# A change to a kernel

A Trainium2 kernel in raw Bass. Each change is traced through the code before it is run; then its result is given, and at the end why.

## The inputs

From the reference program:

~~~python
D_MODEL = 2048
BATCH = 1
SEQ = 256
DEPTH = 1
CHUNK = 64
Q_BLOCK = 128
D_PLE = 256
EPS = 1e-6
POOL_WIDTH = D_MODEL // 2
POOL_WINDOWS = (2, 4, 8, 16)
POOL_GROUPS = len(POOL_WINDOWS)
POOL_GROUP_WIDTH = POOL_WIDTH // POOL_GROUPS
V_HEAD = 128
MLA_HEADS = (D_MODEL // 2) // V_HEAD
MLA_WIDTH = MLA_HEADS * V_HEAD
QK_NOPE = 128
QK_ROPE = 64
QK_HEAD = QK_NOPE + QK_ROPE
Q_LORA = 512
KV_LORA = 512
ROPE_THETA = 10000.0
MIX_WIDTH = POOL_WIDTH + MLA_WIDTH
IN_COLS = POOL_WIDTH + Q_LORA + KV_LORA + QK_ROPE
PEER_HEADS = 8
PEER_NKEYS = 128
PEER_EXPERTS = PEER_NKEYS * PEER_NKEYS
PEER_DKEY = 256
PEER_HALF = PEER_DKEY // 2
PEER_TOPK = 16
PEER_TOK_BLOCK = 128
N_ATT_HEADS = 8
HEAD_DIM = 128
ATT_WIDTH = N_ATT_HEADS * HEAD_DIM
MOBA_BLOCK = 256
MOBA_TOPK = 3
Q_CHUNK = 128
N_SGU_GROUPS = 8
SGU_GROUP_DIM = 128
SGU_WIDTH = N_SGU_GROUPS * SGU_GROUP_DIM
SGU_CHUNK = 128
IN_WIDTH = 4 * ATT_WIDTH + 3 * SGU_WIDTH + 2 * D_MODEL
NEG_INF = -1e30
def setup_inputs(seed=0):
    out = dict(first_inputs(seed))
    for name, value in second_inputs(seed + 1).items():
        if name != "x":
            out[name + "_2"] = value
    return out
def setup_inputs(seed=0):
    import zlib
    import numpy as np
    out = dict(_drawn_inputs(seed))
    spreads = {}
    factors = {'mix_norm_gain': 3.028,
     'q_lat_gain': 8.0,
     'kv_lat_gain': 6.671,
     'q_norm_gain': 8.0,
     'k_norm_gain': 7.377,
     'ple_norm_gain': 193.078,
     'norm_g_2': 8.0,
     'q_norm_g_2': 34.932,
     'k_norm_g_2': 90.876,
     'sgu_norm_g_2': 24.292,
     'b_spatial_2': 9.861,
     'ffn_norm_gain': 4.114}
    for name, (base, spread) in spreads.items():
        noise = np.random.default_rng([zlib.crc32(name.encode()), seed]).standard_normal(out[name].shape)
        drawn = base * np.exp(spread * noise) if base else spread * noise
        out[name] = __import__('jax').numpy.asarray(drawn.astype(out[name].dtype))
    for name, factor in factors.items():
        out[name] = (out[name] * factor).astype(out[name].dtype)
    return out
~~~

## The kernel

This version passes the check below. Parts that the changes do not touch are left out, as marked.

~~~python
from contextlib import ExitStack
import numpy as np
import concourse.bass as bass
from concourse import mybir
F32, F32R = mybir.dt.float32, mybir.dt.float32r
I32, U32 = mybir.dt.int32, mybir.dt.uint32
ALU, ACT = mybir.AluOpType, mybir.ActivationFunctionType
AX = mybir.AxisListType.X
S = 256
NT = 2
D = 2048
DK = 16
EPS = 1e-6
POOL_W, POOL_WINDOWS = 1024, (2, 4, 8, 16)
NH, QN, QR, LORA = 8, 128, 64, 512
# ... lines 16 to 19 left out
CW = 2048
NC = 512
RAW = 4
SPL = 2
GR = 8
UNITS = 16
LAG = 1
DIAGS = 8
TAIL = UNITS - LAG
# ... lines 29 to 43 stand in the diff
SLOT_OF = [slot_of_row(n) for n in range(len(ROW_ORDER))]
ROW_ROUND = [SLOT_OF[:n + 1].count(SLOT_OF[n]) for n in range(len(ROW_ORDER))]
# ... lines 46 to 48 left out
RSTD = 0
KEYS = 41
C_IN, C_ROPE, C_POOL, C_UQ, C_UKV, C_OUT, C_KEYS, C_PQ, C_PROJ, C_GATE, C_IN2, C_MERGE, C_OUT2, CHUNKS = (
# ... lines 52 to 63 stand in the diff
for _n, _w in (("mix", 16), ("ffn", 16), ("ple", 16), ("norm2", 16), ("pool_scale", 8), ("q_lat", 4), ("kv_lat", 4),
# ... lines 65 to 75 left out
SIGNALS = (
# ... lines 77 to 79 left out
    "pool_mm", "pool_hi", "pool_lo", "ypool_mm", "ypool_hi", "ypool_lo",
# ... lines 81 to 87 stand in the diff
    "pv2_mm", "pv2_out", "att_T", "att_hi", "att_lo", "ws_ok",
# ... lines 89 to 92 left out
def build(nc, x, cols, rows, positions, ffn_gain, pool_op, p_t, w_spatial_t, weights, expert_u, expert_v, out):
    with ExitStack() as ctx:
        def sb(name, shape, dt=F32):
            return ctx.enter_context(nc.sbuf_tensor(name, shape, dt))
        def placed():
            return -(-nc.sbuf_base // 32) * 32
        def over(name, base, at, shape, dt=F32R):
# ... lines 100 to 108 stand in the diff
        h = sb("h", [128, NT, D])
        W_at = placed()
        W = sb("W", [128, 20736])
        colv = sb("colv", [128, N_COLS])
        rowv = sb("rowv", [128, N_ROWS])
        ident = sb("ident", [128, 128])
        mask = sb("mask", [128, 2, 256])
        tmp = sb("tmp", [128, 1024])
        pos = sb("pos", [128, NT], I32)
        trig = sb("trig", [128, 2, NT, 32])
        st = sb("st", [128, 96])
        idx = sb("idx", [128, NT, 128], I32)
        gate = sb("gate", [128, NT, 128])
        act = sb("act", [128, NT, 128])
        ps = ctx.enter_context(nc.psum_tensor("ps", [128, 8, 512], F32))
# ... lines 124 to 139 left out
        def two(ap, g):
            return ap[:, 2 * g:2 * g + 2, :].rearrange("p k s -> p (k s)")
        xh = xT[:, 0, :].rearrange("p (k s) -> p k s", k=DK)
        xl = xT[:, 1, :].rearrange("p (k s) -> p k s", k=DK)
# ... lines 144 to 154 left out
        KH, KL = over("KH", W_at, 16384, [CW]), over("KL", W_at, 18432, [CW])
        ropeT = W[0:QR, 20480:20480 + S]
        xn = w(0, NT, D)
        ffn_row = W[:, 14336:14336 + D]
        qb = w(4096, NT, NC)
        qh, ql = over("qh", W_at, 6144, [4, S]), over("ql", W_at, 7168, [4, S])
        s0 = [W[:, 5120:5120 + NC], W[:, 5632:5632 + NC]]
        s1 = W[:, 12288:12288 + D]
        pTs = w(6144, 2, S)
# ... lines 164 to 170 stand in the diff
        sg = tmp[:, :].rearrange("p (t n) -> p t n", t=NT)
# ... lines 172 to 178 left out
        sTh, sTl = over("sTh", W_at, 0, [8, S]), over("sTl", W_at, 7 * AW, [8, S])
        def part2(t, s, n=1):
# ... lines 181 to 187 stand in the diff
            return sem[f"evac{b % 2}"], b // 2 + 1
# ... lines 189 to 205 left out
        two_heads = Topk(2, 0)
        one_head = Topk(1, 256)
        s_now = tmp[:, 0:256]
        def rows_used(eng, n):
            kind, unit, j = ROW_ORDER[n]
            if kind == "u":
                eng.wait_ge(sem["u_used"], 16 * unit + j + 1)
            else:
# ... lines 214 to 219 stand in the diff
            def load_x(part):
                cs = slice(part * NC, (part + 1) * NC)
                for t in range(NT):
                    sp.dma_start(h[:, t, cs], x[t * 128:(t + 1) * 128, cs]).then_inc(sem[f"load_x{part}"], 16)
            load_x(0)
            load_x(1)
            for c in range(CHUNKS):
# ... lines 227 to 229 left out
                if RAW_BEFORE[c] is not None:
# ... lines 231 to 237 stand in the diff
            g.wait_ge(sem["consts"], 1)
            g.affine_select(out=ident[:, :], in_=tmp[:, 0:128], compare_op=ALU.is_equal, fill=0.0, base=0,
# ... lines 240 to 244 left out
                            pattern=[[-1, 128]], channel_multiplier=1).then_inc(sem["consts"], 1)
# ... lines 246 to 262 stand in the diff
            g.affine_select(out=heads(wsT, 8), in_=heads(wsT, 8), compare_op=ALU.is_ge, fill=0.0, base=0,
                            pattern=[[0, 8], [1, 128]], channel_multiplier=-1).then_inc(sem["ws_ok"], 1)
        def tensor_program(pe):
            def matmul3(o, a, b, start, stop):
                pe.matmul(o, a[0], b[0], start=start, stop=False)
                pe.matmul(o, a[0], b[1], start=False, stop=False)
                return pe.matmul(o, a[1], b[0], start=False, stop=stop)
            def block_step(b, c, qn, n_q, q0=0, cols_n=NC, lhs=None, bank=None):
# ... lines 271 to 277 stand in the diff
                    cs = slice(k * cols_n, (k + 1) * cols_n)
                    return pe.matmul(ps[:, (banks_of(b) if bank is None else bank) + t, 0:cols_n], x[:, q0 + qn * 4 + k, s], w_[:, cs], start=start, stop=stop)
                pe.wait_ge(sem["hi_done"], c + 1)
# ... lines 281 to 284 left out
                m.then_inc(sem["hi_used"], 1)
                pe.wait_ge(sem["lo_done"], c + 1)
# ... lines 287 to 289 left out
                m.then_inc(sem["used"], 1)
# ... lines 291 to 300 left out
            def entry(e, part, src=h_of):
                for g in (2 * part, 2 * part + 1):
                    if g >= 4:
                        pe.wait_ge(sem["turned_lo"], 8 * e + g - 3)
                    turn(4 + g % 4, src, g, sem["turned"])
            def entry_ready(e, part):
                pe.wait_ge(sem["turned_lo"], 8 * e + 2 * part + 2)
# ... lines 308 to 352 left out
                    pe.wait_ge(sem["squared"], 2)
# ... lines 354 to 368 left out
            pe.wait_ge(sem["hi_done"], C_ROPE + 1)
# ... lines 370 to 373 left out
            m.then_inc(sem["hi_used"], 1)
            pe.wait_ge(sem["lo_done"], C_ROPE + 1)
            for k in range(DK):
                m = pe.matmul(rope_at, rlo[:, k * QR:(k + 1) * QR], xh[:, k, :], start=False, stop=(k == DK - 1))
            m.then_inc(sem["used"], 1)
# ... lines 379 to 381 left out
            pe.wait_ge(sem["lo_done"], C_POOL + 1)
# ... lines 383 to 389 left out
            pe.transpose(ps[:, 4, 0:128], ident[:, :], ident[:, :]).then_inc(sem["used"], 1)
# ... lines 391 to 455 left out
            for n in range(4):
                block_step(B_OUT + n, C_OUT + 8 + 2 * n, 0, 2, q0=8)
                if n:
                    pe.wait_ge(evac_of(B_OUT + n - 1)[0], evac_of(B_OUT + n - 1)[1])
                    entry(E_FFN, n - 1)
                block_step(B_OUT + n, C_OUT + 9 + 2 * n, 1, 2, q0=8)
# ... lines 462 to 484 stand in the diff
                            m = pe.transpose(ps[:, 2 + g, (2 * k + t) * 128:(2 * k + t + 1) * 128],
                                             qb[:, t, (2 * g + k) * 128:(2 * g + k + 1) * 128], ident[:, :])
                    m.then_inc(sem["query_T"], 1)
            def query_scores(n):
                pe.wait_ge(sem["query_lo"], 2 * n + 2)
                for t in range(NT):
                    for k in range(4):
                        s = slice(t * 128, (t + 1) * 128)
                        c = slice((4 * n + k) * 128, (4 * n + k + 1) * 128)
                        m = matmul3(ps[:, 2 + t, k * 128:(k + 1) * 128], (qh[:, k, s], ql[:, k, s]), (KH[:, c], KL[:, c]), start=True, stop=True)
                    m.then_inc(sem["query_mm"], 1)
# ... lines 496 to 502 stand in the diff
                for n in range(2):
                    b = B_PROJ + 2 * c + n
                    pe.wait_ge(evac_of(b - 2)[0], evac_of(b - 2)[1])
                    for t in range(NT):
                        for k in range(2):
                            cs = slice((n * 2 + k) * NC, (n * 2 + k + 1) * NC)
# ... lines 509 to 520 stand in the diff
                if unit == NH:
                    pe.wait_ge(evac_of(B_PROJ + 2)[0], evac_of(B_PROJ + 2)[1])
                    pe.wait_ge(evac_of(B_PROJ + 3)[0], evac_of(B_PROJ + 3)[1])
                for j in range(16):
# ... lines 525 to 527 left out
                    for b in banks:
                        last = UNITS - 1 if b < 2 else TAIL - 1
# ... lines 530 to 542 stand in the diff
            pe.wait_ge(sem["peer_in"], 8)
            entry(E_PLE, 1)
            for n in range(4):
                for qn in range(4):
# ... lines 547 to 551 left out
                    if n == 3 and qn in (1, 2, 3):
                        if qn == 1:
                            pe.wait_ge(sem["squared"], 6)
# ... lines 555 to 678 left out
        def scalar_program(a):
# ... lines 680 to 685 left out
                        a.wait_ge(sem["used"], SPLIT_BEFORE[c] + 1)
                    else:
                        a.wait_ge(sem["hi_used"], HI_USED[SPLIT_BEFORE[c]])
                        a.wait_ge(sem["lo_done"], SPLIT_BEFORE[c] + 1)
                a.activation(split_into(c)[0], raw[:, RAW_OF[c], :], ACT.Copy).then_inc(sem["hi_done"], 1)
            def entry(e, part, used):
                a.wait_ge(sem["used"], used)
# ... lines 693 to 702 left out
            def square_rows(e, t):
                if t == 0:
                    a.wait_ge(sem["turned_lo"], 8 * e + 8)
                if t:
                    a.wait_ge(sem["squared"], 2 * e + 1)
                a.activation(junk, h[:, t, :], ACT.Square, accum_out=st[:, RSTD + t:RSTD + t + 1]).then_inc(sem["squared"], 1)
            def root(n_mean, ap, mean, done):
                a.wait_ge(sem[mean], n_mean)
                a.activation(ap, ap, ACT.Sqrt).then_inc(sem[done], 1)
# ... lines 712 to 746 left out
            a.wait_ge(sem["used"], C_ROPE + 1)
# ... lines 748 to 800 left out
            a.wait_ge(sem["used"], C_OUT)
            for (dst, g, gain), n in zip(puts, (2, 4, 6, 8, 10, 12)):
                a.wait_ge(sem["head_T"], n)
                s = 1.0 if gain is None else colv[:, gain:gain + 1]
                a.activation(dst[:, g * 512:(g + 1) * 512], ps[:, 4 + g % 4, :], ACT.Copy, scale=s).then_inc(sem["head_put_a"], 1)
# ... lines 806 to 816 left out
            for k in range(0, NH, 2):
                a.wait_ge(sem["prob_T"], k + 1)
                a.activation(pT[:, k, :], ps[:, 4 + k % 4, 0:384], ACT.Copy).then_inc(sem["prob_put_a"], 1)
                if k == 2:
                    split(33)
            a.wait_ge(sem["used"], C_UKV + 4)
# ... lines 823 to 863 stand in the diff
                ap = gate[:, 0, 32 * k:32 * k + 32] if k < 4 else gate[:, 1, :]
                a.wait_ge(sem["gate_in"], k + 1)
                a.activation(ap, ap, ACT.Exp).then_inc(sem["gate_exp"], 1)
# ... lines 867 to 870 left out
            def proj_out(c):
                for n in range(2):
                    b = B_PROJ + 2 * c + n
                    a.wait_ge(*((sem["proj_mm"], c + 1) if n == 0 else (sem["used"], C_PROJ + c + 1)))
# ... lines 875 to 921 stand in the diff
                a.wait_ge(sem["used"], last + 1)
# ... lines 923 to 926 left out
                m.then_inc(evac_of(b)[0], 1)
            for n in range(4):
                for qn in range(4):
# ... lines 930 to 938 left out
                    if n == 0 and qn == 3:
                        root(3, st[:, RSTD:RSTD + NT], "mean_ok", "root_ok")
                        a.wait_ge(sem["rstd_ok"], 3)
# ... lines 942 to 998 left out
                    a.wait_ge(sem["rstd_ok"], 4)
# ... lines 1000 to 1043 left out
        def vector_program(v):
            steps = [0]
            def own(ins):
                ins.then_inc(sem["v_step"], 1)
                steps[0] += 1
                return steps[0]
            def settled(n=None):
                v.wait_ge(sem["v_step"], n or steps[0])
            def split(c):
                hi, lo = split_into(c)
                v.wait_ge(sem["hi_done"], c + 1)
                if c >= SPL and c != C_KEYS:
                    v.wait_ge(sem["used"], SPLIT_BEFORE[c] + 1)
                v.tensor_tensor(lo, raw[:, RAW_OF[c], :], hi.bitcast(F32), ALU.subtract).then_inc(sem["lo_done"], 1)
# ... lines 1058 to 1069 left out
            def row_rstd(e):
                ss = st[:, RSTD:RSTD + NT]
                v.wait_ge(sem["squared"], 2 * e + 2)
                v.tensor_scalar(ss, ss, 1.0 / D, EPS, ALU.mult, ALU.add).then_inc(sem["mean_ok"], 1)
                v.wait_ge(sem["root_ok"], e + 1)
                v.reciprocal(ss, ss).then_inc(sem["rstd_ok"], 1)
                v.wait_ge(sem["rstd_ok"], e + 1)
            def scaled_out(b, c, dst, scale, cols_n=NC):
                v.wait_ge(sem["used"], c + 1)
# ... lines 1079 to 1082 left out
                v.wait_ge(sem["used"], c + 1)
# ... lines 1084 to 1295 left out
            for g in range(NH // 2):
                v.wait_ge(sem["pv_hi"], g + 1)
                v.tensor_tensor(two(xl[:, 8:16, :], g), ps[:, 6 + g % 2, :], two(xh[:, 8:16, :], g).bitcast(F32),
                                ALU.subtract).then_inc(sem["pv_lo"], 1)
            for n in range(4):
                split(34 + 2 * n)
                if n:
                    entry(E_FFN, n - 1)
# ... lines 1304 to 1326 stand in the diff
                        lambda s_, o, i: v.max_index(i[:, 0:8], o[:, 0:8], s_),
# ... lines 1328 to 1335 left out
            def best_keys(tk, scores, best, best_f, between):
                top16([(scores[:, k, j, :], best[:, k, j, :], tk.best_u[:, k, j, :]) for k in range(tk.nh) for j in range(2)], between)
                settled()
                own(v.tensor_copy(best_f, tk.best_u))
# ... lines 1340 to 1369 left out
            def gates_in(t, cs):
                n = (cs.stop - cs.start) // 16
                g3 = heads(gate[:, t, cs], n)
                settled()
                own(v.tensor_copy(st[:, 72:72 + n].unsqueeze(2), g3[:, :, 0:1]))
                settled()
                v.tensor_tensor(g3, g3, per_head(st[:, 72:72 + n], n, 16), ALU.subtract).then_inc(sem["gate_in"], 1)
# ... lines 1377 to 1386 left out
            def unit_weights(unit):
                t, cs = unit // NH, slice(16 * (unit % NH), 16 * (unit % NH) + 16)
                v.wait_ge(sem["act_ok"], unit + 1)
                v.tensor_tensor(act[:, t, cs], act[:, t, cs], gate[:, t, cs], ALU.mult).then_inc(sem["w_ok"], 1)
            def dot(unit, j):
                t, n, c = unit // NH, ROW_AT["u", unit, j], 16 * (unit % NH) + j
                row_landed(v, n)
                slot = slots[SLOT_OF[n]]
                v.tensor_tensor_reduce(slot, slot, xn[:, t, :], 1.0, 0.0, ALU.mult, ALU.add, act[:, t, c:c + 1]).then_inc(sem["u_used"], 1)
            def peer_in(t, bank, b):
                cs = slice(b * NC, (b + 1) * NC)
# ... lines 1398 to 1439 stand in the diff
                best_keys(one_head, s1[:, n * 256:(n + 1) * 256].rearrange("p (h a b) -> p h a b", h=1, a=2),
                          best1v[:, n:n + 1], best1_fv[:, n:n + 1], nothing)
# ... lines 1442 to 1465 stand in the diff
                    if p == 7 and j == 6:
# ... lines 1467 to 1471 left out
            v.wait_ge(sem["v_used"], 16 * TAIL)
# ... lines 1473 to 1580 left out
                    v.wait_ge(sem["used"], c + 1)
# ... lines 1582 to 1586 left out
                    v.wait_ge(sem["used"], c + 1)
# ... lines 1588 to 1641 left out
def blocks_of(wt):
    K, N = wt.shape
    return wt.reshape(K // 512, 4, 128, N // NC, NC).transpose(3, 0, 2, 1, 4).reshape(-1, 128, CW)
def kernel(**inputs):
# ... lines 1646 to 1651 left out
    rope = np.zeros((128, CW), f32)
# ... lines 1653 to 1665 stand in the diff
    cols = np.concatenate([col(a["mix_norm_gain"]), col(a["ffn_norm_gain"]), col(a["ple_norm_gain"]), col(a["norm_g_2"]), col(a["pool_scale"]),
# ... lines 1667 to 1672 left out
    for g, win in enumerate(POOL_WINDOWS):
        for t in range(S):
            lo = max(0, t - win + 1)
# ... lines 1676 to 1690 left out
~~~

## The check

Each version is built for the chip and then run in the instruction-level simulator with its race detector on. The run must end, and the outputs must be finite and agree with the reference within bounds. A version can fail by a data race, a semaphore race, a deadlock, NaN or inf, wrong values, a read of memory that it has not written, or a refusal by the build. The simulator fills memory that was never written with NaN and refuses most reads of bytes that still belong to an earlier tile.

## Change 1, to the kernel above

~~~diff
--- before.py
+++ after.py
@@ -29,15 +29,17 @@
 ROW_ORDER = ([("u", unit, j) for unit in range(LAG) for j in range(16)]
              + [(kind, unit, j) for p in range(UNITS) for j in range(16) for kind, unit in (("u", p + LAG), ("v", p)) if unit < UNITS])
 ROW_AT = {what: n for n, what in enumerate(ROW_ORDER)}
-FEW_ROWS = 48
+FEW_ROWS = ROW_AT["u", 4, 0]
 LAST_ROWS = 16
-SCHEDULE = (["d", "", "", "d", "", "", "", "d", "", "d", "", "", ""],
-            ["rw", "r", "rd", "r", "rd", "r", "rd", "rr", "rd", "rr", "r", "rr", "r"],
-            ["rw", "r", "r", "ro", "r", "rs", "r", "rr", "r", "rr", "r", "rr", "r"],
-            ["rw", "r", "r", "ro", "r", "r", "r", "rr", "r", "rr", "r", "rr", "r"])
+SCHEDULE = {
+    "head": ["r", "r", "", "r", "", "r", "", "r", "", "r", "", "r", "r"],
+    1: ["r", "", "r", "", "r", "", "r", "r", "", "r", "r", "r", ""],
+    2: ["r", "rd", "r", "r", "rd", "r", "r", "rd", "r", "r", "rd", "r", "rr"],
+    3: ["r", "r", "r", "r", "r", "r", "r", "r", "r", "r", "r", "r", ""],
+}
 def slot_of_row(n):
     if n < FEW_ROWS:
-        return n % 4
+        return (0, 1, 2, 3, 8, 9)[n % 6]
     if n >= len(ROW_ORDER) - LAST_ROWS:
         return (0, 1, 4, 5, 6, 7)[n % 6]
     return n % GR
@@ -52,12 +54,14 @@
     0, 16, 17, 18, 21, 25, 41, 42, 58, 60, 76, 132, 180, 196)
 B_IN, B_ROPE, B_UQ, B_UKV, B_POOL, B_OUT, B_PQ, B_PROJ, B_GATE, B_IN2, B_MERGE, B_OUT2 = (
     0, 4, 5, 8, 12, 16, 20, 24, 28, 32, 46, 62)
-TWO_RAW = range(C_PQ + 6, C_GATE + 2)
+TWO_RAW = range(C_PQ + 4, C_GATE + 2)
+ONE_SPLIT = range(C_PQ + 4, C_PROJ)
 RAW_OF = [c % 2 if c in TWO_RAW else c % RAW for c in range(CHUNKS)]
 RAW_ROUND = [RAW_OF[:c + 1].count(RAW_OF[c]) for c in range(CHUNKS)]
 RAW_BEFORE = [max((b for b in range(c) if RAW_OF[b] == RAW_OF[c]), default=None) for c in range(CHUNKS)]
 OTHER_CHUNKS = (C_POOL, C_KEYS, C_PROJ, C_PROJ + 1)
-SPLIT_BEFORE = [c - 2 * SPL if c - SPL == C_KEYS else c - SPL for c in range(CHUNKS)]
+BUF_OF = [0 if c in ONE_SPLIT else c % SPL for c in range(CHUNKS)]
+SPLIT_BEFORE = [max((b for b in range(c) if BUF_OF[b] == BUF_OF[c] and b != C_KEYS), default=None) for c in range(CHUNKS)]
 HI_USED = [sum(b not in OTHER_CHUNKS for b in range(c + 1)) for c in range(CHUNKS)]
 E_MIX, E_FFN, E_PLE, E_NORM2, E_MERGED = range(5)
 COLS, _at = {}, 0
@@ -81,7 +85,7 @@
     "head_sq", "head_mean", "head_root", "heads_ok", "head_T", "head_put_v", "head_put_a",
     "score_mm", "score_masked", "score_max", "score_exp", "prob_ok", "prob_T", "prob_put_v", "prob_put_a",
     "pv_mm", "pv_hi", "pv_lo",
-    "proj_mm", "query_T", "query_hi", "query_lo", "query_mm", "query_out", "pT_hi", "pT_lo", "chosen",
+    "proj_mm", "ffn_sq", "half_out", "query_T", "query_hi", "query_lo", "query_mm", "query_out", "pT_hi", "pT_lo", "chosen",
     "idx1_ok", "u_used", "v_used", "tail_used", "gate_in", "gate_exp", "act_ok", "w_ok", "diag_ok", "peer_in", "emb_ok",
     "grp_sq", "grp_mean", "grp_root", "grp_ok", "silu_a", "head2_T", "head2_put_v", "head2_put_a",
     "score2_mm", "score2_masked", "score2_max", "score2_exp", "prob2_ok", "prob2_T", "prob2_put_v", "prob2_put_a",
@@ -100,9 +104,11 @@
             return nc.alloc_sbuf_tensor_at(name, [128] + shape, dt, offset=base + 4 * at)
         sem = {n: ctx.enter_context(nc.semaphore(n)) for n in SIGNALS}
         landed = [ctx.enter_context(nc.semaphore(f"landed{r}")) for r in range(RAW)]
-        row_in = [ctx.enter_context(nc.semaphore(f"row_in{r}")) for r in range(GR)]
+        row_in = [ctx.enter_context(nc.semaphore(f"row_in{r}")) for r in range(GR + 2)]
         raw = sb("raw", [128, RAW, CW])
+        whi_at = placed()
         whi = sb("whi", [128, SPL, CW], F32R)
+        wlo_at = placed()
         wlo = sb("wlo", [128, SPL, CW], F32R)
         xT_at = placed()
         xT = sb("xT", [128, 2, DK * S], F32R)
@@ -164,7 +170,8 @@
         pTh, pTl = over("pTh", W_at, 6656, [2, S]), over("pTl", W_at, 7168, [2, S])
         proj = w(16384, NT, D)
         xT_rows = over("xT_rows", xT_at, 0, [4, D], F32)
-        slots = [W[:, 8192:8192 + D], W[:, 10240:10240 + D], raw[:, 2, :], raw[:, 3, :]] + [xT_rows[:, r, :] for r in range(4)]
+        slots = [W[:, 8192:8192 + D], W[:, 10240:10240 + D], raw[:, 2, :], raw[:, 3, :]] + [xT_rows[:, r, :] for r in range(4)] + [
+            over("whi_row", whi_at, CW, [D], F32)[:, :], over("wlo_row", wlo_at, CW, [D], F32)[:, :]]
         diag = w(14336, DIAGS, 128)
         best1, best1_f = W[:, 15360:15616], W[:, 15616:15872]
         junk = ps[:, 4:8, :].rearrange("p a b -> p (a b)")
@@ -181,7 +188,7 @@
             return B[:, t, s * AW:(s + n) * AW]
         o2 = [part2(0, 0), part2(1, 0)]
         def split_into(c):
-            return (KH[:, :], KL[:, :]) if c == C_KEYS else (whi[:, c % SPL, :], wlo[:, c % SPL, :])
+            return (KH[:, :], KL[:, :]) if c == C_KEYS else (whi[:, BUF_OF[c], :], wlo[:, BUF_OF[c], :])
         def banks_of(b):
             return 2 * (b % 2)
         def evac_of(b):
@@ -214,6 +221,8 @@
                 eng.wait_ge(sem["v_used"], 16 * unit + j + 1)
                 if unit >= TAIL:
                     eng.wait_ge(sem["tail_used"], 16 * (unit - TAIL) + j + 1)
+        def slot_left(eng, slot):
+            rows_used(eng, max(n for n in range(len(ROW_ORDER)) if SLOT_OF[n] == slot))
         def row_landed(eng, n):
             eng.wait_ge(row_in[SLOT_OF[n]], 16 * ROW_ROUND[n])
         def sync_program(sp):
@@ -231,7 +240,7 @@
                     sp.wait_ge(sem["lo_done"], RAW_BEFORE[c] + 1)
                 if c == TWO_RAW.stop:
                     for slot in (2, 3):
-                        rows_used(sp, max(n for n in range(len(ROW_ORDER)) if SLOT_OF[n] == slot))
+                        slot_left(sp, slot)
                 sp.dma_start(raw[:, RAW_OF[c], :], weights[c]).then_inc(landed[RAW_OF[c]], 16)
         def gpsimd_program(g):
             g.memset(tmp[:, 0:128], 1.0).then_inc(sem["consts"], 1)
@@ -246,17 +255,19 @@
             def gather(dst, table, t, c, signal):
                 g.indirect_dma_start(dst, None, table[:, :],
                                      bass.IndirectOffsetOnAxis(idx[:, t, c:c + 1], 0)).then_inc(signal, 16)
-            g.wait_ge(sem["lo_done"], TWO_RAW.start)
+            g.wait_ge(sem["lo_done"], C_PQ + 2)
             for n, (kind, unit, j) in enumerate(ROW_ORDER):
                 if ROW_BEFORE[n] is not None:
                     rows_used(g, ROW_BEFORE[n])
+                if n == 4:
+                    g.wait_ge(sem["used"], C_PQ + 4)
                 if n == FEW_ROWS:
                     g.wait_ge(sem["used"], C_PROJ)
                 if kind == "u" and j == 0:
                     if unit >= NH:
                         g.wait_ge(sem["idx1_ok"], unit - NH + 1)
-                    elif unit % 2 == 0:
-                        g.wait_ge(sem["chosen"], unit // 2 + 1)
+                    elif unit < 2 or unit % 2 == 0:
+                        g.wait_ge(sem["chosen"], (1, 2, 3, 3, 4, 4, 5, 5)[unit])
                 t, c = unit // NH, 16 * (unit % NH) + j
                 gather(slots[SLOT_OF[n]], expert_u if kind == "u" else expert_v, t, c, row_in[SLOT_OF[n]])
             g.wait_ge(sem["load_ws"], 16)
@@ -271,7 +282,7 @@
                 lh, ll = lhs or (xh, xl)
                 if qn == 0 and b >= 2:
                     pe.wait_ge(evac_of(b - 2)[0], evac_of(b - 2)[1])
-                hi, lo = whi[:, c % SPL, :], wlo[:, c % SPL, :]
+                hi, lo = whi[:, BUF_OF[c], :], wlo[:, BUF_OF[c], :]
                 nk = 4 if cols_n == NC else DK
                 def product(k, t, x, w_, start, stop):
                     s = slice(t * 128, (t + 1) * 128)
@@ -462,23 +473,51 @@
             pe.wait_ge(sem["lo_done"], C_KEYS + 1)
             pe.wait_ge(sem["turned_lo"], 8 * E_FFN + 5)
             pe.transpose(ps[:, 4, 0:128], ident[:, :], ident[:, :]).then_inc(sem["used"], 1)
+            def half_step(g, i, between):
+                c = C_PQ + 2 * g + i
+                hi, lo = whi[:, BUF_OF[c], :], wlo[:, BUF_OF[c], :]
+                def product(k, t, x, w_, start, stop):
+                    return pe.matmul(ps[:, 4 * g + t, 0:256], x[:, 8 * i + k, t * 128:(t + 1) * 128], w_[:, k * 256:(k + 1) * 256],
+                                     start=start, stop=stop)
+                pe.wait_ge(sem["hi_done"], c + 1)
+                for k in range(8):
+                    if k in between:
+                        between[k]()
+                    for t in range(NT):
+                        product(k, t, xh, hi, i == 0 and k == 0, False)
+                        m = product(k, t, xl, hi, False, False)
+                m.then_inc(sem["hi_used"], 1)
+                pe.wait_ge(sem["lo_done"], c + 1)
+                for k in range(8):
+                    for t in range(NT):
+                        m = product(k, t, xh, lo, False, i == 1 and k == 7)
+                m.then_inc(sem["used"], 1)
+            def last_entry():
+                pe.wait_ge(evac_of(B_OUT + 3)[0], evac_of(B_OUT + 3)[1])
+                entry(E_FFN, 3)
+            def head_turn(g):
+                if g == 0:
+                    pe.wait_ge(sem["half_out"], 1)
+                else:
+                    pe.wait_ge(evac_of(B_PQ)[0], evac_of(B_PQ)[1])
+                    pe.wait_ge(sem["query_out"], 2)
+                for k in range(2):
+                    for t in range(NT):
+                        m = pe.transpose(ps[:, 2 + g, (2 * k + t) * 128:(2 * k + t + 1) * 128],
+                                         qb[:, t, (2 * g + k) * 128:(2 * g + k + 1) * 128], ident[:, :])
+                m.then_inc(sem["query_T"], 1)
+            def head_scores(g):
+                pe.wait_ge(sem["query_lo"], g + 1)
+                for t in range(NT):
+                    for k in (2 * g, 2 * g + 1):
+                        s, c = slice(t * 128, (t + 1) * 128), slice(k * 128, (k + 1) * 128)
+                        m = matmul3(ps[:, 2 + t, c], (qh[:, k, s], ql[:, k, s]), (KH[:, c], KL[:, c]), start=True, stop=True)
+                    m.then_inc(sem["query_mm"], 1)
             def query_step(i):
-                if i == 0:
-                    entry_ready(E_FFN, 0)
-                if i < 3:
-                    entry_ready(E_FFN, i)
-                if i == 3:
-                    entry_ready(E_FFN, 3)
                 block_step(B_PQ + i // 4, C_PQ + i, i % 4, 4, bank=0)
-                if i == 1:
-                    pe.wait_ge(evac_of(B_OUT + 3)[0], evac_of(B_OUT + 3)[1])
-                    entry(E_FFN, 3)
             def query_turn(n):
                 pe.wait_ge(evac_of(B_PQ + n)[0], evac_of(B_PQ + n)[1])
-                if n == 0:
-                    pe.wait_ge(evac_of(B_OUT + 3)[0], evac_of(B_OUT + 3)[1])
-                else:
-                    pe.wait_ge(sem["query_out"], 2 * n)
+                pe.wait_ge(sem["query_out"], 2 * n + 2)
                 for g in range(2):
                     for k in range(2):
                         for t in range(NT):
@@ -496,7 +535,7 @@
             def proj_step(c):
                 if c == 0:
                     pe.wait_ge(sem["pT_lo"], 1)
-                    pe.wait_ge(sem["query_out"], 8)
+                    pe.wait_ge(sem["query_out"], 10)
                     pe.wait_ge(evac_of(B_PQ + 3)[0], evac_of(B_PQ + 3)[1])
                 pe.wait_ge(sem["lo_done"], C_PROJ + c + 1)
                 hi, lo = whi[:, (C_PROJ + c) % SPL, :], wlo[:, (C_PROJ + c) % SPL, :]
@@ -509,12 +548,16 @@
                             m = matmul3(ps[:, banks_of(b) + t, :], (pTh[:, k, t * 128:(t + 1) * 128], pTl[:, k, t * 128:(t + 1) * 128]),
                                         (hi[:, cs], lo[:, cs]), start=(k == 0), stop=(k == 1))
                     m.then_inc(sem["proj_mm"] if n == 0 else sem["used"], 1)
-            for n in range(3):
-                for i in range(4 * n, 4 * n + 4):
-                    query_step(i)
-                query_turn(n)
-                query_scores(n)
-            pe.wait_ge(sem["squared"], 4)
+            entry_ready(E_FFN, 1)
+            half_step(0, 0, {3: last_entry})
+            entry_ready(E_FFN, 2)
+            half_step(0, 1, {4: lambda: entry_ready(E_FFN, 3)})
+            half_step(1, 0, {3: lambda: head_turn(0), 6: lambda: head_scores(0)})
+            half_step(1, 1, {})
+            head_turn(1)
+            head_scores(1)
+            query_step(4)
+            query_step(5)
             for unit in range(UNITS):
                 t = unit // NH
                 banks = range(4) if unit < TAIL else range(2)
@@ -530,13 +573,17 @@
                         m = pe.matmul(ps[:, (4 if t == 0 else 0) + b, :], diag[:, i % DIAGS, :], slots[SLOT_OF[n]][:, b * NC:(b + 1) * NC],
                                       start=(unit % NH == 0 and j == 0), stop=(unit == (last if t else NH - 1) and j == 15))
                     m.then_inc(sem["v_used"], 1)
-                    if unit == 0 and j in (1, 4, 7, 10):
-                        query_step(12 + j // 3)
-                    if unit == 1 and j == 1:
-                        query_turn(3)
-                    if unit == 1 and j == 4:
-                        query_scores(3)
-                    if unit == 4 and j in (3, 9):
+                    if unit == 0 and j in (0, 2):
+                        query_step(6 + j // 2)
+                    if unit == 1 and j in (2, 5, 8, 11):
+                        query_step(8 + j // 3)
+                    if unit == 2 and j in (4, 7, 10, 13):
+                        query_step(11 + j // 3)
+                    if (unit, j) in ((0, 4), (1, 13), (3, 0)):
+                        query_turn((unit + 3) // 2 if unit else 1)
+                    if (unit, j) in ((0, 6), (1, 15), (3, 2)):
+                        query_scores((unit + 3) // 2 if unit else 1)
+                    if unit == 5 and j in (3, 9):
                         proj_step(j // 9)
             pe.wait_ge(sem["peer_in"], 7)
             entry(E_PLE, 0)
@@ -823,41 +870,63 @@
             for g in range(NH // 2):
                 a.wait_ge(sem["pv_mm"], g + 1)
                 a.activation(two(xh[:, 8:16, :], g), ps[:, 6 + g % 2, :], ACT.Copy).then_inc(sem["pv_hi"], 1)
+            def ffn_squares(n):
+                for t in range(NT):
+                    if n == 3 and t:
+                        a.wait_ge(sem["squared"], 3)
+                    elif n + t:
+                        a.wait_ge(sem["ffn_sq"], 2 * n + t)
+                    a.activation(tmp[:, 0:NC], h[:, t, n * NC:(n + 1) * NC], ACT.Square,
+                                 accum_out=st[:, 16 + 4 * t + n:17 + 4 * t + n]).then_inc(sem["squared" if n == 3 else "ffn_sq"], 1)
             for n in range(4):
                 split(34 + 2 * n)
                 if n:
                     entry(E_FFN, n - 1, C_OUT + 9 + 2 * n)
                 split(35 + 2 * n)
+                if n:
+                    ffn_squares(n - 1)
             load("ffn", ffn_row, ffn_gain.broadcast_to([128, D]))
             split(42)
+            split(43)
+            a.wait_ge(*evac_of(B_OUT + 3))
+            ffn_squares(3)
+            entry(E_FFN, 3, C_KEYS + 1)
+            split(44)
+            root(2, st[:, RSTD:RSTD + NT], "mean_ok", "root_ok")
+            split(45)
+            a.wait_ge(sem["rstd_ok"], 2)
             def query_step(i):
-                split(43 + i)
-                if i == 1:
-                    entry(E_FFN, 3, C_KEYS + 1)
-                    square_rows(E_FFN, 0)
-                if i == 2:
-                    square_rows(E_FFN, 1)
-                if i == 3:
-                    root(2, st[:, RSTD:RSTD + NT], "mean_ok", "root_ok")
-                    a.wait_ge(sem["rstd_ok"], 2)
+                split(C_PQ + i)
+            def head_out(g):
+                a.wait_ge(sem["used"], C_PQ + 2 * g + 2)
+                cs = slice(g * 256, (g + 1) * 256)
+                for t in range(NT):
+                    m = a.activation(qb[:, t, cs], ps[:, 4 * g + t, 0:256], ACT.Copy, scale=st[:, RSTD + t:RSTD + t + 1])
+                m.then_inc(evac_of(B_PQ)[0] if g else sem["half_out"], 1)
+            def head_turn(g):
+                a.wait_ge(sem["query_T"], g + 1)
+                a.activation(two(qh, g), ps[:, 2 + g, :], ACT.Copy).then_inc(sem["query_hi"], 1)
+            def head_scores(g):
+                cs = slice(g * 256, (g + 1) * 256)
+                for t in range(NT):
+                    a.wait_ge(sem["query_mm"], 2 * g + t + 1)
+                    a.activation((s1 if t else s0[0])[:, cs], ps[:, 2 + t, cs], ACT.Copy).then_inc(sem["query_out"], 1)
             def query_block_out(n):
                 a.wait_ge(sem["used"], C_PQ + 4 * n + 4)
-                if n:
-                    a.wait_ge(sem["query_T"], 2 * n)
+                a.wait_ge(sem["query_T"], 2 * n)
                 for t in range(NT):
                     m = a.activation(qb[:, t, :], ps[:, t, :], ACT.Copy, scale=st[:, RSTD + t:RSTD + t + 1])
                 m.then_inc(evac_of(B_PQ + n)[0], 1)
             def query_turn(n):
                 for g in range(2):
                     a.wait_ge(sem["query_T"], 2 * n + g + 1)
-                    if n:
-                        a.wait_ge(sem["query_mm"], 2 * n)
+                    a.wait_ge(sem["query_mm"], 2 * n + 2)
                     a.activation(two(qh, g), ps[:, 2 + g, :], ACT.Copy).then_inc(sem["query_hi"], 1)
             def query_scores(n):
                 for t in range(NT):
-                    a.wait_ge(sem["query_mm"], 2 * n + t + 1)
+                    a.wait_ge(sem["query_mm"], 2 * n + t + 3)
                     if t == 0 and n >= 2:
-                        a.wait_ge(sem["chosen"], n - 1)
+                        a.wait_ge(sem["chosen"], n)
                     dst = s1[:, n * NC:(n + 1) * NC] if t else s0[n % 2]
                     a.activation(dst, ps[:, 2 + t, :], ACT.Copy).then_inc(sem["query_out"], 1)
             def gate_exps(k):
@@ -875,47 +944,54 @@
                     for t in range(NT):
                         m = a.activation(proj[:, t, (2 * c + n) * NC:(2 * c + n + 1) * NC], ps[:, banks_of(b) + t, :], ACT.Copy)
                     m.then_inc(evac_of(b)[0], 1)
-            for n in range(3):
-                for i in range(4 * n, 4 * n + 4):
-                    query_step(i)
-                query_block_out(n)
-                query_turn(n)
-                query_scores(n)
-                if n == 1:
-                    gate_exps(0)
+            for g in range(2):
+                head_out(g)
+                head_turn(g)
+                head_scores(g)
+            query_step(4)
+            gate_exps(0)
+            query_step(5)
             for unit in range(UNITS):
                 t = unit // NH
                 gelu_unit(unit)
+                if unit == 0:
+                    query_step(6)
+                if unit in (1, 3, 4):
+                    gate_exps((unit + 2) // 2 if unit > 1 else 1)
                 a.wait_ge(sem["w_ok"], unit + 1)
                 for j in range(16):
                     i, c = 16 * unit + j, 16 * (unit % NH) + j
                     if i >= DIAGS:
                         a.wait_ge(sem["v_used"], i - DIAGS + 1)
                     a.activation(diag[:, i % DIAGS, :], ident[:, :], ACT.Copy, scale=act[:, t, c:c + 1]).then_inc(sem["diag_ok"], 1)
-                    if unit == 0 and j in (1, 4, 7, 10):
-                        query_step(12 + j // 3)
-                    if unit == 1 and j == 3:
-                        query_turn(3)
-                    if unit == 1 and j == 6:
-                        query_scores(3)
-                    if unit in (1, 2, 3) and j == 1:
-                        gate_exps(unit)
-                    if unit == 3 and j == 0:
-                        a.wait_ge(sem["query_mm"], 8)
+                    if unit == 0 and j == 1:
+                        query_step(7)
+                    if unit == 1 and j in (1, 4, 7, 10):
+                        query_step(8 + j // 3)
+                    if unit == 2 and j in (3, 6, 9, 12):
+                        query_step(11 + j // 3)
+                    if (unit, j) in ((0, 4), (1, 12), (2, 15)):
+                        query_block_out(unit + 1)
+                    if (unit, j) in ((0, 4), (1, 13), (3, 0)):
+                        query_turn((unit + 3) // 2 if unit else 1)
+                    if (unit, j) in ((0, 6), (1, 15), (3, 2)):
+                        query_scores((unit + 3) // 2 if unit else 1)
+                    if unit == 4 and j == 0:
+                        a.wait_ge(sem["query_mm"], 10)
                         a.wait_ge(sem["query_lo"], 8)
                         load("p", pTs, p_t.rearrange("p (k s) -> p k s", k=2))
-                    if unit == 3 and j == 8:
+                    if unit == 4 and j == 8:
                         a.wait_ge(sem["load_p"], 16)
                         a.activation(pTh[:, :, :], pTs, ACT.Copy).then_inc(sem["pT_hi"], 1)
-                        split(59)
-                    if unit == 4 and j in (8, 14):
+                        split(C_PROJ)
+                        slot_left(a, 8)
+                        split(C_PROJ + 1)
+                    if unit == 5 and j in (8, 14):
                         proj_out(j // 14)
-                    if unit == 5 and j in (2, 8):
+                    if unit == 6 and j in (2, 8):
                         split(60 + j // 8)
                     if unit == 7 and j == 4:
                         gate_exps(4)
-                if unit == 0:
-                    query_block_out(3)
             entry(E_PLE, 0, C_GATE)
             entry(E_PLE, 1, C_GATE)
             def sigmoids(b, last, sg_free, n):
@@ -1304,23 +1380,31 @@
                 split(35 + 2 * n)
                 residual_in(B_OUT + n, C_OUT + 9 + 2 * n, slice(n * NC, (n + 1) * NC))
             split(42)
+            split(43)
+            v.wait_ge(sem["squared"], 4)
+            own(v.tensor_reduce(st[:, RSTD:RSTD + NT], st[:, 16:24].rearrange("p (t n) -> p t n", t=NT), AX, ALU.add))
+            settled()
+            v.tensor_scalar(st[:, RSTD:RSTD + NT], st[:, RSTD:RSTD + NT], 1.0 / D, EPS, ALU.mult, ALU.add).then_inc(sem["mean_ok"], 1)
+            entry(E_FFN, 3)
+            split(44)
+            v.wait_ge(sem["root_ok"], 2)
+            v.reciprocal(st[:, RSTD:RSTD + NT], st[:, RSTD:RSTD + NT]).then_inc(sem["rstd_ok"], 1)
+            v.wait_ge(sem["rstd_ok"], 2)
+            split(45)
             def query_step(i):
-                split(43 + i)
-                if i == 1:
-                    entry(E_FFN, 3)
-                if i == 3:
-                    row_rstd(E_FFN)
+                split(C_PQ + i)
+            def head_turn(g):
+                v.wait_ge(sem["query_hi"], g + 1)
+                v.tensor_tensor(two(ql, g), ps[:, 2 + g, :], two(qh, g).bitcast(F32), ALU.subtract).then_inc(sem["query_lo"], 1)
             def query_turn(n):
                 for g in range(2):
                     v.wait_ge(sem["query_hi"], 2 * n + g + 1)
                     v.tensor_tensor(two(ql, g), ps[:, 2 + g, :], two(qh, g).bitcast(F32), ALU.subtract).then_inc(sem["query_lo"], 1)
-            for i in range(4):
-                query_step(i)
-            query_turn(0)
-            v.wait_ge(sem["load_ffn"], 16)
-            v.wait_ge(*evac_of(B_OUT + 3))
-            for t in range(NT):
-                own(v.scalar_tensor_tensor(xn[:, t, :], h[:, t, :], st[:, RSTD + t:RSTD + t + 1], ffn_row, ALU.mult, ALU.mult))
+            def normed_rows():
+                v.wait_ge(sem["load_ffn"], 16)
+                v.wait_ge(*evac_of(B_OUT + 3))
+                for t in range(NT):
+                    own(v.scalar_tensor_tensor(xn[:, t, :], h[:, t, :], st[:, RSTD + t:RSTD + t + 1], ffn_row, ALU.mult, ALU.mult))
             def top16(sets, between):
                 last = [steps[0]] * len(sets)
                 todo = [lambda s_, o, i: v.max(o[:, 0:8], s_),
@@ -1398,42 +1482,73 @@
                 v.tensor_tensor(h[:, t, cs], ps[:, bank + b, :], h[:, t, cs], ALU.add).then_inc(sem["peer_in"], 1)
             def pair_cols(n):
                 return slice(32 * n, 32 * n + 32)
-            def at_step(n):
-                todo = iter(SCHEDULE[n])
-                chunks = iter(range(4, 8) if n == 0 else range(12, 16))
-                rows_ = iter(range(16))
-                def go():
-                    for what in next(todo):
-                        if what == "d":
-                            query_step(next(chunks))
-                        elif what == "s":
-                            query_turn(n + 1)
-                        elif what == "w":
-                            unit_weights(n - 1)
-                        elif what == "o":
-                            gates_out(0, pair_cols(n - 1), n - 1)
-                        else:
-                            dot(n, next(rows_))
-                return go
-            for n in range(4):
-                hd, go = 2 * n, at_step(n)
-                v.wait_ge(sem["query_out"], 2 * n + 1)
-                best_keys(two_heads, s0[n % 2].rearrange("p (h a b) -> p h a b", h=2, a=2), two_heads.best, two_heads.best_f, go)
-                best_experts(two_heads, two_heads.best, two_heads.best_f, idx[:, 0, hd * 16:(hd + 2) * 16].rearrange("p (h a) -> p h a", h=2),
-                             gate[:, 0, hd * 16:(hd + 2) * 16], go, sem["chosen"])
-                gates_in(0, pair_cols(n))
-                if n == 0:
-                    query_turn(1)
-                    for j in range(16):
-                        dot(0, j)
-                        if j == 1:
-                            gates_out(0, pair_cols(0), 0)
-                        if j in (2, 5, 8, 11):
-                            query_step(8 + j // 3)
-                        if j == 14:
-                            query_turn(2)
             def nothing():
                 pass
+            def at_step(what, unit, row, chunk):
+                todo, rows_, chunks = iter(SCHEDULE[what]), iter(range(row, 16)), iter(range(chunk, chunk + 4))
+                def go():
+                    for do in next(todo):
+                        if do == "d":
+                            query_step(next(chunks))
+                        else:
+                            dot(unit, next(rows_))
+                return go
+            def choose_head(g, go):
+                v.wait_ge(sem["query_out"], 2 * g + 1)
+                cs = slice(g * 16, (g + 1) * 16)
+                best_keys(one_head, s0[0][:, g * 256:(g + 1) * 256].rearrange("p (h a b) -> p h a b", h=1, a=2), one_head.best, one_head.best_f, go)
+                best_experts(one_head, one_head.best, one_head.best_f, idx[:, 0, cs].unsqueeze(1), gate[:, 0, cs], go, sem["chosen"])
+            def choose_pair(n, go):
+                cs = pair_cols(n)
+                v.wait_ge(sem["query_out"], 2 * n + 3)
+                best_keys(two_heads, s0[n % 2].rearrange("p (h a b) -> p h a b", h=2, a=2), two_heads.best, two_heads.best_f, go)
+                best_experts(two_heads, two_heads.best, two_heads.best_f, idx[:, 0, cs].rearrange("p (h a) -> p h a", h=2), gate[:, 0, cs], go, sem["chosen"])
+                gates_in(0, cs)
+            head_turn(0)
+            choose_head(0, nothing)
+            head_turn(1)
+            normed_rows()
+            choose_head(1, at_step("head", 0, 0, 0))
+            gates_in(0, pair_cols(0))
+            for j in range(8, 16):
+                dot(0, j)
+                if j in (9, 12):
+                    query_step(4 + j // 12)
+                if j == 11:
+                    gates_out(0, pair_cols(0), 0)
+            for j in range(8):
+                dot(1, j)
+                if j == 0:
+                    unit_weights(0)
+                if j in (0, 2):
+                    query_step(6 + j // 2)
+                if j == 5:
+                    query_turn(1)
+            choose_pair(1, at_step(1, 1, 8, 0))
+            for j in range(16):
+                dot(2, j)
+                if j == 0:
+                    unit_weights(1)
+                if j == 3:
+                    gates_out(0, pair_cols(1), 1)
+                if j in (1, 4, 7, 10):
+                    query_step(8 + j // 3)
+                if j == 13:
+                    query_turn(2)
+            for j in range(2):
+                dot(3, j)
+                if j == 0:
+                    unit_weights(2)
+            choose_pair(2, at_step(2, 3, 2, 12))
+            for j in range(4):
+                dot(4, j)
+                if j == 0:
+                    unit_weights(3)
+                if j == 1:
+                    query_turn(3)
+                if j == 2:
+                    gates_out(0, pair_cols(2), 2)
+            choose_pair(3, at_step(3, 4, 4, 0))
             best1v = best1.rearrange("p (n a b) -> p n a b", n=NH, a=2)
             best1_fv = best1_f.rearrange("p (n a b) -> p n a b", n=NH, a=2)
             def keys_later(n):
@@ -1442,24 +1557,26 @@
             def experts_later(n):
                 best_experts(one_head, best1v[:, n:n + 1], best1_fv[:, n:n + 1], idx[:, 1, n * 16:(n + 1) * 16].unsqueeze(1),
                              gate[:, 1, n * 16:(n + 1) * 16], nothing, sem["idx1_ok"])
-            v.wait_ge(sem["query_out"], 8)
-            for p in range(3, TAIL):
+            v.wait_ge(sem["query_out"], 10)
+            for p in range(4, TAIL):
                 for j in range(16):
                     dot(p + LAG, j)
                     if j == 0:
                         unit_weights(p)
-                    if p == 3 and j == 4:
+                    if p == 4 and j == 4:
                         gates_out(0, pair_cols(3), 3)
-                    if 3 <= p < 7:
-                        if j in (2, 8):
-                            keys_later(2 * (p - 3) + j // 8)
-                        if j in (5, 11):
-                            experts_later(2 * (p - 3) + j // 11)
-                    if p == 3 and j == 13:
+                    if p < 7:
+                        if j in (1, 6, 11) and 3 * (p - 4) + j // 5 < NH:
+                            keys_later(3 * (p - 4) + j // 5)
+                        if j in (3, 8, 13) and 3 * (p - 4) + j // 5 < NH:
+                            experts_later(3 * (p - 4) + j // 5)
+                    if p == 4 and j == 14:
                         v.wait_ge(sem["pT_hi"], 1)
                         v.tensor_tensor(pTl[:, :, :], pTs, pTh[:, :, :].bitcast(F32), ALU.subtract).then_inc(sem["pT_lo"], 1)
-                        split(59)
-                    if p == 5 and j in (4, 10):
+                        split(C_PROJ)
+                        slot_left(v, 9)
+                        split(C_PROJ + 1)
+                    if p == 6 and j in (4, 10):
                         split(60 + j // 10)
                     if p == 7 and j == 1:
                         gates_in(1, slice(0, 128))
@@ -1653,13 +1770,15 @@
     rope[:, :DK * QR] = w_in[:, D:].reshape(DK, 128, QR).transpose(1, 0, 2).reshape(128, DK * QR)
     pool = a["w_pool"].reshape(4, 2, 128, 256).transpose(2, 0, 1, 3).reshape(1, 128, CW)
     keys = np.stack([a["sub_k1"], a["sub_k2"]], 1).transpose(3, 0, 1, 2).reshape(1, 128, CW)
+    w_pq = a["w_pq"]
+    first = w_pq[:, :NC].reshape(2, 8, 128, 2, 256).transpose(3, 0, 2, 1, 4).reshape(4, 128, CW)
     proj = a["w_ple_proj"].reshape(2, 128, 4, NC).transpose(1, 2, 0, 3).reshape(128, 2, CW).transpose(1, 0, 2)
     n = AW
     ga, gb = blocks_of(w_in_2[:, 7 * n:7 * n + D]), blocks_of(w_in_2[:, 7 * n + D:])
     pa, pb = blocks_of(a["w_proj_a_2"]), blocks_of(a["w_proj_b_2"])
     merge = [c for i in range(4) for c in (ga[4 * i:4 * i + 4], pa[2 * i:2 * i + 2], gb[4 * i:4 * i + 4], pb[2 * i:2 * i + 2])]
     weights = np.concatenate([blocks_of(w_in[:, :D]), rope[None], pool, blocks_of(a["w_uq"]), blocks_of(a["w_ukv"]),
-                              blocks_of(a["w_out"][:POOL_W]), blocks_of(a["w_out"][POOL_W:]), keys, blocks_of(a["w_pq"]), proj, blocks_of(a["w_ple_gate"]),
+                              blocks_of(a["w_out"][:POOL_W]), blocks_of(a["w_out"][POOL_W:]), keys, first, blocks_of(w_pq[:, NC:]), proj, blocks_of(a["w_ple_gate"]),
                               blocks_of(w_in_2[:, :7 * n])] + merge + [blocks_of(a["w_out_2"])])
     def col(v):
         return v.reshape(-1, 128).T
~~~

### Trace

1. The hunks in order.
- FEW_ROWS becomes ROW_AT["u",4,0]; early rows use six slots (0,1,2,3,8,9).
- TWO_RAW starts at C_PQ+4=46; ONE_SPLIT = 46..57; BUF_OF and SPLIT_BEFORE are redefined.
- New semaphores: ffn_sq, half_out, row_in8, row_in9. Slots 8 and 9 are the second halves of whi and wlo.
- slot_left helper; the gather gets new waits (lo_done C_PQ+2, used C_PQ+4 at n=4, a chosen tuple).
- Tensor: half_step with banks 4g+t, head_turn into bank 2+g, head_scores, and the query steps moved to other units.
- Scalar: ffn_squares into st[16:24], head_out, head_turn, a new step order, proj moved one unit later.
- Vector: tensor_reduce of the squares, head-wise top-k, a new dot order.
- Host: the first four PQ chunks are relaid as 2 column halves by 2 K halves.

2. Row order. LAG=1: n=0..15 are u0; then u(p+1,j), v(p,j) alternate. u(1,0)=16, u(2,0)=48, u(3,0)=80, u(4,0)=112. FEW_ROWS=112, slots n%6 for n<112, then n%8. Slot 8 takes n%6=4, last n=106 (106=6·17+4): u or v? (106-16)=90, even, p=2, offset 90-64=26, j=13, so u(3,13). Slot 9: last n=107, v(2,13). slot_left(8) waits u_used≥16·3+14=62; slot_left(9) waits v_used≥46. Scalar waits only slot 8 before writing whi buffer 1, and vector only slot 9 before wlo buffer 1. These match the halves they write.

3. Chunk buffers. C_PROJ=58, C_PQ=42, C_KEYS=41. BUF_OF: 42→0, 43→1, 44→0, 45→1, 46..57→0, 58→0, 59→1. SPLIT_BEFORE: 42→40, 43→39 (41 excluded), 44→42, 45→43, 46→44, 47→46, ..., 58→57, 59→45. Slot 8 begins at n=4, after used≥C_PQ+4=46, meaning chunk 45 is consumed. Is used counted one per chunk? Chunk 41 has its dummy transpose increment, so used=46 follows chunk 45's last matmul. The vector split of 45 read whi buffer 1 before that: the PE waited lo_done≥46. Closed.

4. Raw. Slots 2 and 3 are raw[2], raw[3]. Last chunks there: RAW_OF 42→2, 43→3, 44→0, 45→1, 46→0. Raw 2 was last read by the lo split of 42 and raw 3 by that of 43; the gather waits lo_done≥C_PQ+2=44, so splits 0..43 are done. Closed. Raw 0 and 1 alternate: 46→0 follows 44, 47→1 follows 45.
Slots 0 and 1 are W[8192:12288]. The old gather wait was lo_done 48; the new one is 44, plus chosen≥1 for unit 0, and chosen 1 needs query_out 2, hence the heads' chain. That chain lies after all the attention work. ffn_row 14336 and s1 12288 are outside both slots.

5. HI_USED counts chunks except OTHER_CHUNKS; half_step gives one hi_used and one used each. Split 47 waits hi_used for chunk 46 and used 47. PE order has half_step 0..3, then query_step 4..15, so counts agree.

6. half_step bits: bank 4g+t, columns 0:256. i=0, k=0 starts. Banks 4,5 for g=0; 8 banks exist, and for g=1 the index is 4+t+... 4·1+t=4,5. For g=0, 4g+t=t: banks 0,1. So banks 0,1 for g=0 and 4,5 for g=1. Do banks 0,1 lie free? B_OUT+2 and +3: banks_of(18)=0, banks_of(19)=2. Bank 0,1 hold block 18, evacuated by residual_in(18); PE waited evac_of(18) before the entry at n=3. Closed.
For g=1, banks 4,5 were entry turn banks 4+g%4. entry(E_FFN,3) turns g=6,7 into banks 6,7; entry 2 turns g=4,5 into banks 4,5. half_step(0,1) calls entry_ready(E_FFN,3), waiting turned_lo≥8·1+8=16, all groups read by vector. turned_lo follows scalar's hi read. Banks 4,5 free. ACT Square writes tmp now, not junk in banks 4-7.

7. entry_ready(e,1) waits turned_lo≥12: groups 0..3, so xT k 0..7 are ready (two k per group), and half 0 uses k 0..7. half_step(0,1) uses k 8..15: entry_ready(2) gives k≤11, and the callback at k=4 (k index 12) waits for 16. The lambda fires before product k=4. Good.

8. last_entry inside half_step(0,0) at k=3: turn waits turned_lo≥8+g-3 =11,12 for g=6,7. It waits evac(19), which vector's residual_in(19) supplies, before split(42). Scalar: split 42, split 43, evac wait, ffn_squares(3), entry(3, used C_KEYS+1=42). Does used 42 precede entry's write? xT k 12..15 was the old xh; used 42 means chunk 41's dummy transpose, after the out products that read xh[8:16]. PE then issues turns after that. Scalar's split 43 needs HI_USED[39], fine. Vector: split 42, split 43, squared≥4, reduce, entry(3), split 44. Half_step(0,0) ends waiting lo_done 43; its hi products before that stop at the last_entry only. No cycle: scalar's entry needs turned from PE, PE at k=3 needs hi_done 43 and evac(19), both given. Split 44 on scalar needs hi_used of 42, given after the k loop.

9. squared count: previous E_FFN squares were 2. New n==3, t=0 waits ffn_sq≥6, t=1 waits squared≥3; total 4. ffn_sq: n=0,t=0 none; n=0,t=1 waits 1; n=1,t=0 waits 2; ... n=2,t=1 waits 5; all serial on tmp. Does anything else hold tmp[0:512] then? ffn_squares(n-1) after entry(E_FFN,n-1), which has waited residual n-1 through PE's turns. tmp is also s_now and sg, attention and gate stages. Does residual_in on vector use tmp? Its body is left out. The last attention tmp use precedes prob/pv reads; the scalar has pv copies before, which depend on the attention probabilities.
h column n read: ready since turned depends on evac. For n=3, evac(19) is awaited. Does evac count both t? Its line is left out, but normed rows rely on that wait as well.

10. st[16:24]: do later top-k users write st[16..]? They come later on vector, after the reduce settled. Earlier users of 16:24 were head statistics of the attention stage; those end before the B_OUT blocks. The accumulator overwrites with each activation. Layout 16+4t+n, reduced as (t n) over n: right.

11. head_out(0): used≥44; reads banks 0,1, writes qb[:,:,0:256], half_out. head_turn(0) on PE within half_step(1,0) at k=3: half_out wait; scalar reaches head_out after rstd_ok 2 and split 45. Split 45 on scalar needs hi_used of chunk 43, given by half_step(0,1); on vector needs used 44. half_step(1,0) first needs hi_done 45 (split 44): given before root. Root waits mean_ok 2, from vector after squared 4. Vector split 44 needs used 43. All before. head_turn(0) writes bank 2, which held block 19, evacuated. Transposes occupy columns 0..511 of bank 2 exactly (4×128). Scalar copies to qh k=0,1. head_scores(0) waits query_lo≥1, then writes bank 2+t columns 0:256. Bank 2 was read by ACT and by vector for lo; query_lo covers both. start=True per (t,k) with groups closed after three matmuls in sequence: fine.
Head_turn(1) writes bank 3 columns 0..511, after evac(B_PQ) and query_out≥2. query_out 2 means both score reads ended. Head_scores(1) waits query_lo 2, writes columns 256:512.

12. evac(B_PQ)=20: sem evac0, value 11. half_out takes one separate increment and head_out(1) gives the single evac, so evac0 reaches 11 once. qb[256:512] written before. Good. qb is W 4096..5119 and 4608+ per t.
query_step(4): block B_PQ+1=21, chunk 46, bank 0; qn=0 waits evac(19). Banks 0,1 were read by head_out(0); does PE know? It passed half_out wait. Closed. For block 22 it waits evac(20), yet bank 0 is overwritten after block 21 is read; query_step(8) comes after query_turn(1), which waits evac(21). Block 23: query_step(12) at unit 2 j=7 (11+7//3=13)? j=4→12, 7→13, 10→14, 13→15. Query_turn(2) at (1,13): (1+3)//2=2, waits evac(22). Unit 1: j=2→8, 5→9, 8→10, 11→11. Closed. (3,0) gives turn 3.

13. query_turn(n) needs query_out 2n+2: n=1 → 4, heads 0,1 gave 4. query_scores(n) waits query_lo 2n+2=4, scalar query_mm 2n+t+3 = 5,6; PE issued heads 4 plus 2 each. n=2 on scalar: chosen≥2: s0[0] was read by heads 0 and 1, chosen 1 and 2. n=3: chosen≥3 for s0[1], pair 1. Gather tuple (1,2,3,3,4,4,5,5) matches five signals.

14. Vector-scalar cycles: choose_head(1) runs SCHEDULE "head" entries: "r" at 0,1,3,5,7,9,11,12 = 8 rows, so dot(0,0..7), followed by 8..15. Key 1: r at 0,2,4,6,7,9,10,11 = 8 rows, from row 8. Key 2: r count: 0r,1rd,2r,3r,4rd,5r,6r,7rd,8r,9r,10rd,11r,12rr = 14, from 2: 16. Chunks d: 4, 12..15. Key 3: 12 r, from 4. Good. All length 13 like the former lists.

15. Row slot cycle: unit 0 u rows in six slots reuse only earlier u rows. Gather order alternates u1,v0; v0 rows need w_ok(0), which vector gives after dot(1,0). The gather of u(1,j) waits for slot of n-6, v(0,j-3). Dot(1,8..) inside choose_pair(1) needs v_used of j around 5..; PE's v loop for unit 0 must do query_step(6) after j=0, 7 after j=2, query_turn(1) after j=4, scores after 6. choose_pair(1) waits query_out≥5, after PE j=6. Gather for v(0,6) is n=16+13=29, slot n=23 = v(0,3): used. Vector before choose_pair did dot 1,0..7: u(1,7)=n 30 needs n=24 u(1,4). Closed. query_turn(1) on vector after dot(1,5): PE reaches turn after v j=4, n=25, gather needs 19=v(0,1): fine.
Vector dot(1,5) n=26, needs n=20. Good. Scalar's query_block_out(1) at diag j=4 needs used 50: split 49 at j=1, fed to PE's query_step(7) after v j=2. But split 49 on vector comes after dot(1,2), and dot(1,2) is n=20 needing 14=u(0,14). Fine. DIAGS 8: diag j≤4 need no v_used. Closed.

16. Unit 1, PE turns 2 at j=13, scores j=15; scalar query_block_out(2) at diag 12 (used 54: PE step 11 at j=11), needs v_used≥i-7=16+12-7=21 for diag 12. PE at j=11 needs split 53: scalar at j=10 and vector after dot(2,10). Vector query_turn(2) after dot(2,13): n=48+26=74 needs 68=u(2,10). Fine. Scalar turn at diag 13 waits query_T 5, from PE after v j=13, needing diag_ok for i=29! Diag 13 is issued before the turn check in the same iteration, so i=29 is available. Scores at j=15 likewise. At (0,4) and (0,6) PE does the v matmul j then turn, scalar emits diag j first. At (3,0), (3,2) equal. Query_block_out(3) at (2,15): used 58, PE step 15 at j=13; split 57 scalar at j=12, vector via d entry 10.

17. Choose_pair(2) waits query_out 7 (n=2: 2n+3), from PE unit 1 j=15: v(1,15) is n=79, gather needs 73=v(1,12). Vector before did dot(3,0),(3,1): n=80,82 need 74,76, u rows done; the in-order gather passes 79, 81. v(2,0) n=81 needs 75. unit_weights(2) after dot(3,0) needs act_ok(2), gelu after all dots of unit 2 and gates_out(1). But pair 1 supplies gate columns for units 2,3 and gates_out(1) sits after dot(2,3). Closed. In choose_pair(2) entry "d" chunks 13..15 need used from PE unit 2 v rows j=4..10; dots interleave: the first d follows rows 2,3. Split 54 needs used 54, done in unit 1. Split 55 needs chunk 54 consumed, PE after v(2,4): n=89 needs 83=v(2,1). Rows dotted by then u(3,2..6): n≤92, gather needs 86. Split 57 (fourth d, after row 11 or so, with dot(3,12) n=104 needing 98 u): chunk 56 after v(2,10), n=101 needs 95, v(2,7). No cycle. Scalar gelu(3) precedes unit 3 only.

18. Crossing FEW_ROWS=112: used≥58, then slots 4..7 in xT: query reads of xh ended at chunk 57. PE step 15 after v(2,13)=n 107 <112. Good. u(4,0) also waits chosen 4, from choose_pair(2); its rows are u3 only, n≤110. Closed. Vector then dots (4,0..3), turn 3 at j=1: PE (3,0) needs w_ok(3), after dot(4,0). v(3,0) n=113, fine.

19. proj: split(59) at unit 4 j=8 on scalar waits slot_left(8), u_used 62, long past; raw chunk 59 lands in raw 1, chunk 58 raw 0. Scalar load p into pTs W[6144..] over qh: waits query_mm 10 and query_lo 8. Total query_mm 4+6=10. Vector at p=4 j=14 needs pT_hi; scalar unit 4 j=8 follows v_used 65 and its load. dot(5,14) rows need v(4) only from earlier j. PE proj_step at unit 5. Closed. gate_exps: 0, then unit 1→1, unit 3→(5//2)=2, unit 4→3, 4 later: gate_in counts pair 3 in order. gates_out waits not printed, order equal. keys_later: 3(p-4)+j//5 over p=4..6, j 1,6,11→0,1,2; 3..5; 6,7: eight heads; idx1 signals for unit 8+ in time.

20. Host layout: first reshapes w_pq[:, :512] as (K half, k, 128, col half, 256), transposed (col half, K half, 128, k, 256): chunk 2g+i, matching column k*256. Good. Slots 8 and 9 are F32 tensors placed over the F32R buffers, as xT_rows is.

21. Weighing: no fault stands. The riskiest new access is gathering rows into the second halves of whi and wlo, closed by `g.wait_ge(sem["used"], C_PQ + 4)` at n=4 and by `slot_left` on the way out. Residual risk lies in tmp use under left-out lines and cross-engine orders the race detector judges. The forecast is a pass.

Verdict before the run: it passes the check (chance of passing: 73 in 100).

### Result

The version failed with a data race.

~~~text
RaceCondition: Single-core race (core 0)
READ(W) without proper synchronization with prior op WRITE(W) which is DVE instruction #273, but this READ is only synchronized with DVE instructions through #272.
Prior Instruction I-12527 : DVE TensorScalarPtr wait:S[evac1]>=10 out=[dt.float32@W_set:[[20736, 128], [1, 2048]]] in=[dt.float32@h_set:[[4096, 128], [1, 2048]], dt.float32@st_set:[[96, 128], [1, 1]], dt.float32@W_set+14336:[[20736, 128], [1, 2048]]] op0=AluOpType.mult reverse0=False op1=AluOpType.mult reverse1=False apply_transpose=False is_tensor_scalar_addr=False is_scalar_tensor_tensor=True is_tensor_tensor_scan=False negate_second_output=False  update:S[v_step]++1
Current Instruction I-12531 : DVE TENSOR_TENSOR_REDUCE wait:S[row_in0]>=16 out=[dt.float32@W_set+8192:[[20736, 128], [1, 2048]], dt.float32@act_set:[[256, 128], [1, 1]]] in=[dt.float32@W_set+8192:[[20736, 128], [1, 2048]], dt.float32@W_set:[[20736, 128], [1, 2048]], 0, 1] isa_opcode=174 verify=True op_name=TENSOR_TENSOR_REDUCE rd1_en=True subdim=0 shape=CustomDveShape.TTSS imm2=0.0 row=1 perf_max=0 stateful=False 
~~~

## Trying a fix

Prior I-12527, DVE #273, is `own(v.scalar_tensor_tensor(xn[:, t, :], ...))` for t=0: `W` at offset 0, 2048 columns, after `evac1`>=10. Current I-12531 is `dot(0, 0)`: it works on the row at `W`+8192 after `row_in0`>=16 and reads `xn[:, 0, :]`, ordered only through #272. The change made `normed_rows` run directly before `choose_head(1, at_step("head", 0, 0, 0))`, and the first entry of `SCHEDULE["head"]` is "r". The old first round had no "r", so its dots came after whole rounds of waits. `query_out` and `row_in0` do not follow the `xn` writes, and queue order is no completion. A wait on `v_step` covering both writes is needed. A `settled()` closing `normed_rows` stands before every dot. At other printed places, `unit_weights` waits for `act_ok`, which likely follows that unit's last dot and so the earlier `gates_out`.

~~~diff
--- before.py
+++ after.py
@@ -1406,4 +1406,5 @@
                 for t in range(NT):
                     own(v.scalar_tensor_tensor(xn[:, t, :], h[:, t, :], st[:, RSTD + t:RSTD + t + 1], ffn_row, ALU.mult, ALU.mult))
+                settled()
             def top16(sets, between):
                 last = [steps[0]] * len(sets)
~~~

Both `xn` writes increment `v_step` through `own`, so the new wait asks for the full count so far and the first dot is ordered after them. It waits only for vector work already issued, so it adds no cycle and changes no count. The remaining risk is a second fault hidden behind this one, in the reordered top-k scratch, `tmp`, or the rows in slots 8 and 9, where some lines are left out. A pass is the likelier outcome. Chance of passing: 77 in 100.

The patched version passed the check.

The pass confirms that the missing order was the one between the `xn` writes and the first dots. The patch cures the fault; the patched version was not run on a chip. All of change 1 stays; `choose_head(1, ...)` now starts only after both `xn` writes have completed. A `settled()` ahead of the first dot inside `go` would also do. The try says that a wait covering both writes is needed; the first dots read only `xn[:, 0, :]`, so a wait covering the t=0 write would have been enough for them. The remark on `unit_weights` rests partly on left-out lines.

## Why change 1 failed

Without an explicit drain between, a Vector read of what Vector wrote needs a wait that covers that write, as the message shows and the Trainium skill's Vector engine page agrees. Before change 1 the `settled()` in `best_keys` stood between the `xn` writes and the first dot. On a chip harm is unlikely: that page measured one intervening Vector op removing the stale read, and the t=1 write of 2048 elements always stands between.

The trace in hindsight. Step 14 is where the fault was missed. It rightly counted `"head"` as "r at 0,1,3,5,7,9,11,12 = 8 rows" and never asked who had written `xn` before `dot(0,0)`. `dot` shows `row_landed` as its only wait, and `best_keys` shows `settled()` only after `top16(..., between)`. No step listed the protection that the new order removed.

Step 15 also errs: with six slots, u(1,j) at n=16+2j reuses the slot of n-6, which is u(1,j-3) for j≥3, not v(0,j-3); its own later figure, n=30 after u(1,4), shows this. Step 6 first gives banks 4,5 for g=0, then corrects itself to 0,1. Step 4 says that the first `chosen` needs query_out 2, but `choose_head(0, nothing)` waits for `query_out` 2*0+1 = 1. Step 2 gives slots n%8 for all rows from 112 on, but `slot_of_row` places the last 16 rows by `(0, 1, 4, 5, 6, 7)[n % 6]`. None of these bears on the race. Step 21's "no fault stands" is false, since the race on `xn` stood.

To carry over. When a reorder moves a Vector read ahead of a wait that used to precede it, as into a callback that runs before the next `settled()`, check that a wait at or before the read covers the latest Vector write of its operand, since a semaphore for gathered rows covers that write only if the gather was itself ordered after it.
